# A change to a kernel

A Trainium2 kernel in raw Bass. Each change is traced through the code before it is run; then its result is given, and at the end why.

## The inputs

From the reference program:

~~~python
D_MODEL = 1024
BATCH = 1
SEQ = 256
DEPTH = 2
D_MIX = 2 * D_MODEL
CONV_WIDTH = 4
EPS = 1e-6
N_ADA = 6
SSD_INNER = D_MIX // 2
SSD_HEADDIM = 64
SSD_HEADS = SSD_INNER // SSD_HEADDIM
SSD_GROUPS = 2
SSD_HPG = SSD_HEADS // SSD_GROUPS
SSD_STATE = 128
SSD_CHUNK = 128
SSD_CONV_DIM = SSD_INNER + 2 * SSD_GROUPS * SSD_STATE
HG_WIDTH = D_MIX // 4
HG_EXPAND = 128
HG_HEADS = HG_WIDTH // HG_EXPAND
HG_CHUNK = 64
LRU_WIDTH = D_MIX // 4
LRU_BLOCKS = 8
LRU_BLOCK_W = LRU_WIDTH // LRU_BLOCKS
LRU_C = 8.0
N_EXPERTS = 64
TOP_K = 8
N_EXPERT_GROUPS = 8
E_PER_GROUP = N_EXPERTS // N_EXPERT_GROUPS
TOPK_GROUPS = 4
D_EXPERT = 256
D_SHARED = 256
ROUTED_SCALE = 2.5
MASK_SCORE = -1.0e4
MOE_BLOCK = 256
IN_SIZES = (SSD_INNER, SSD_CONV_DIM, SSD_HEADS, HG_WIDTH, HG_WIDTH, HG_WIDTH, HG_WIDTH, LRU_WIDTH, LRU_WIDTH)
IN_SPLITS = tuple(int(s) for s in np.cumsum(IN_SIZES)[:-1])
D_IN = int(sum(IN_SIZES))
kernel_name = 'hybrid_ssd_hgrn2_rglru_moe_adaln'
~~~

The reference program's inputs, by name, type and shape:

~~~text
x: float32 [1, 256, 1024]
c: float32 [1, 1024]
ada_w: float32 [2, 1024, 6144]
ada_b: float32 [2, 6144]
norm_mix_w: float32 [2, 1024]
norm_ffn_w: float32 [2, 1024]
w_in: float32 [2, 1024, 5648]
ssd_conv_w: float32 [2, 4, 1536]
ssd_conv_b: float32 [2, 1536]
ssd_dt_bias: float32 [2, 16]
ssd_a_log: float32 [2, 16]
ssd_d: float32 [2, 16]
ssd_norm_w: float32 [2, 1024]
hg_lower_bounds: float32 [2, 512]
hg_norm_w: float32 [2, 512]
lru_conv_w: float32 [2, 4, 512]
lru_conv_b: float32 [2, 512]
lru_wa: float32 [2, 8, 64, 64]
lru_ba: float32 [2, 512]
lru_wx: float32 [2, 8, 64, 64]
lru_bx: float32 [2, 512]
lru_lambda: float32 [2, 512]
lru_norm_w: float32 [2, 512]
w_out: float32 [2, 2048, 1024]
router_w: float32 [2, 1024, 64]
router_bias: float32 [2, 64]
exp_gate: float32 [2, 64, 1024, 256]
exp_up: float32 [2, 64, 1024, 256]
exp_down: float32 [2, 64, 256, 1024]
sh_gate: float32 [2, 1024, 256]
sh_up: float32 [2, 1024, 256]
sh_down: float32 [2, 256, 1024]
final_norm_w: float32 [1024]
~~~

## The kernel

This version passes the check below. Parts that the changes do not touch are left out, as marked.

~~~python
import concourse.bass as bass
from concourse import mybir
from contextlib import ExitStack
fp32 = mybir.dt.float32
fp32r = mybir.dt.float32r
uint32 = mybir.dt.uint32
ALU = mybir.AluOpType
ACT = mybir.ActivationFunctionType
AXL = mybir.AxisListType
P = 128
L, T, D = 2, 256, 1024
TT = T // P
KD = D // P
EPS = 1e-6
SSD_IN, SSD_HEADS, SSD_HD, SSD_N = 1024, 16, 64, 128
CH_XBC = (SSD_IN + 4 * SSD_N) // P
HG_H = 4
LRU_J = 4
D_IN = 5648
C_Z, C_XBC, C_DT = 0, SSD_IN, SSD_IN + CH_XBC * P
C_HQ = C_DT + SSD_HEADS
C_HF, C_HV, C_HG, C_LG, C_LX = (C_HQ + 512 * i for i in range(1, 6))
KY = 16
E, DE = 64, 256
SCALE = 2.5
NEG = -1.0e30
RING = 9
W_COLS = ([C_XBC + 256 * i for i in range(6)] + [C_DT] + [C_HF, C_HF + 256, C_HQ, C_HQ + 256]
          + [C_Z + 256 * i for i in range(4)] + [C_LX, C_LX + 256, C_HV, C_HV + 256, C_LG, C_LG + 256,
                                                 C_HG, C_HG + 256])
N_W = len(W_COLS)
U_ADA_MIX = 0
U_W = U_ADA_MIX + 12
U_ADA_FFN = U_W + N_W
U_OUT = U_ADA_FFN + 12
U_MOE = U_OUT + 8 + 2
UNITS = U_MOE + 3 * (E + 1)
PADS = (U_OUT + 8, U_OUT + 9)
assert UNITS % RING == 0
(W_XBC, W_DT, W_HF, W_HQ, W_Z, W_LX, W_HV, W_LG, W_HG) = 0, 6, 7, 9, 11, 15, 17, 19, 21
DVE_UNITS = list(range(W_XBC, W_DT + 1)) + [W_LX, W_LX + 1]
W_BANKS = 3
R_CW, R_CB, R_LCW, R_LCB, R_BA, R_BX, R_LAM, R_LNW, R_HNW, R_SNW, R_LB, R_END = (
    0, 48, 60, 76, 80, 84, 88, 92, 96, 100, 108, 116)
LEVELS = 8
N_PE = U_OUT + 8
N_X = E + 1
X_IT = 3
def slot_of(u):
    return u % RING
def weight_of(u):
    return 0 if u in PADS else 32 if u >= U_MOE and (u - U_MOE) % 3 < 2 else 16
def filled(u):
    return sum(weight_of(q) for q in range(slot_of(u), u + 1, RING))
def per_layer(s):
    return sum(weight_of(q) for q in range(s, UNITS, RING))
def build(nc, a, out):
    ctx = ExitStack()
    with ctx:
        def sem(name):
            return ctx.enter_context(nc.semaphore(name))
        def sb(name, shape, dt=fp32, stack=ctx):
            return stack.enter_context(nc.sbuf_tensor(name, [P] + shape, dt))
        def bcast(ap, axis, n):
            shape = list(ap.shape)
            shape.insert(axis, n)
            return ap.unsqueeze(axis).broadcast_to(shape)
        ring = sb("ring", [RING, 2048])
        x = sb("x", [TT, D])
        ident = sb("ident", [P])
        tri = sb("tri", [P])
        neg = sb("neg", [P])
        ones = sb("ones", [P])
        lt8 = sb("lt8", [64])
        masks = sb("masks", [LEVELS, P], uint32)
        cact = sb("cact", [KD])
        craw = sb("craw", [KD])
        prow = sb("prow", [P])
# ... lines 79 to 82 left out
        gates = sb("gates", [2, D])
# ... lines 84 to 121 left out
        moe = ExitStack()
        xhi = sb("xhi", [KD, T], fp32r, moe)
        xlo = sb("xlo", [KD, T], fp32r, moe)
        h2T = sb("h2T", [KD, T], stack=moe)
        xn2 = sb("xn2", [TT, D], stack=moe)
        whi = [sb(f"whi{i}", [2048], fp32r, moe) for i in range(3)]
        wlo = [sb(f"wlo{i}", [2048], fp32r, moe) for i in range(3)]
        hTh = sb("hTh", [2, T], fp32r, moe)
        hTl = sb("hTl", [2, T], fp32r, moe)
        sg = sb("sg", [TT, DE], stack=moe)
        h = sb("h", [TT, DE], stack=moe)
        rw = sb("rw", [KD, E], stack=moe)
        sc = sb("sc", [TT, E], stack=moe)
        sel = sb("sel", [TT, E], stack=moe)
        rep = sb("rep", [TT, E], stack=moe)
        wts = sb("wts", [TT, E + 1], stack=moe)
        m8 = sb("m8", [TT, 8, 8], stack=moe)
        gsc = sb("gsc", [TT, 8], stack=moe)
        cmp_ = sb("cmp", [2, TT * 64], stack=moe)
        gm = sb("gm", [2, TT, 8], stack=moe)
        t8 = sb("t8", [TT, 8], stack=moe)
        wsum = sb("wsum", [2, TT], stack=moe)
        tmp2 = sb("tmp2", [512], stack=moe)
        moe.close()
        fin = ExitStack()
        fnw = sb("fnw", [D], stack=fin)
        xo = sb("xo", [TT, D], stack=fin)
        fin.close()
        pb = [ctx.enter_context(nc.psum_tensor(f"pb{i}", [P, 512], fp32)) for i in range(8)]
# ... lines 151 to 153 left out
        slots_taken = sem("slots_taken")
        layer_done = sem("layer_done")
        const_in = sem("const_in")
# ... lines 157 to 162 left out
        S = {n: sem(n) for n in SIGNALS}
        def ring_unit(u):
            return ring[:, slot_of(u), :]
        def wait_unit(eng, l, u, it=0):
            eng.wait_ge(full[slot_of(u)], l * per_layer(slot_of(u)) + filled(u) + it * weight_of(u))
        def wait_pe_unit(eng, l, u):
            eng.wait_ge(pe_unit, l * N_PE + u + 1)
        def wait_split(eng, l, j, n):
            eng.wait_ge(x_lo[j], l * N_X + (N_X + 1) + n)
        block = ctx.enter_context(nc.Block())
        @block.sync
        def _(sp):
            ada = a["ada_w"].rearrange("l (p k) (g c) -> l g p k c", p=P, g=6)
# ... lines 176 to 197 left out
            def pair_unit(l, u, src):
                slot_free(l, u)
                sp.dma_start(ring_unit(u).rearrange("p (k c) -> p k c", k=2), src).then_inc(full[slot_of(u)], 16)
            def expert_units(l, n, it, g, up, down):
                u = U_MOE + 3 * n
                for half in range(2):
                    slot_free(l, u + half, it)
                    dst, c = ring_unit(u + half), 1024 * half
                    sp.dma_start(dst[:, 0:1024], g[:, c:c + 1024]).then_inc(full[slot_of(u + half)], 16)
                    sp.dma_start(dst[:, 1024:2048], up[:, c:c + 1024]).then_inc(full[slot_of(u + half)], 16)
                slot_free(l, u + 2, it)
                sp.dma_start(ring_unit(u + 2).rearrange("p (k c) -> p k c", k=2),
                             down).then_inc(full[slot_of(u + 2)], 16)
            def routed(l, n, it=0):
                e = l * E + X_IT * it + (n - 1)
                expert_units(l, n, it, gate_w[e], up_w[e], down_w[e])
            for j in range(3):
                sp.sem_inc(x_lo[j], N_X)
            with sp.Fori(0, L) as l:
                for q in range(12):
# ... lines 218 to 231 left out
                    for n in range(1, X_IT + 1):
                        routed(l, n, it)
                routed(l, E)
            sp.wait_ge(fin_dve, 5)
            sp.dma_start(out.rearrange("b (t p) d -> p (b t) d", p=P), xo[:, :, :]).then_inc(out_sem, 16)
            sp.wait_ge(out_sem, 16)
        @block.scalar
        def _(act):
            A = nc.scalar.activation
            for i, t in enumerate((ident, tri, neg, ones)):
                act.dma_start(t[:, :], a["consts"][:, P * i:P * i + P]).then_inc(const_in, 16)
            act.dma_start(lt8[:, :], a["consts"][:, 4 * P:4 * P + 64]).then_inc(const_in, 16)
            act.dma_start(masks[:, :, :], a["masks"].rearrange("p (l t) -> p l t", l=LEVELS)).then_inc(const_in, 16)
            act.dma_start(craw[:, :], a["c"].rearrange("b (p k) -> (b p) k", p=P)).then_inc(const_in, 16)
            act.dma_start(x[:, :, :], a["x"].rearrange("b (t p) d -> p (b t) d", p=P)).then_inc(const_in, 16)
            act.wait_ge(const_in, 16 * 8)
            A(cact[:, :], craw[:, :], ACT.Silu).then_inc(silu_c, 1)
            def small_params(l):
                rows = [(R_CW, 48, a["ssd_conv_w"][l].rearrange("w (c p) -> (w c) p", p=P)),
                        (R_CB, 12, a["ssd_conv_b"][l].rearrange("(c p) -> c p", p=P)),
                        (R_LCW, 16, a["lru_conv_w"][l].rearrange("w (c p) -> (w c) p", p=P))]
                rows += [(r, n, a[k][l].rearrange("(c p) -> c p", p=P)) for r, n, k in (
                    (R_LCB, 4, "lru_conv_b"), (R_BA, 4, "lru_ba"), (R_BX, 4, "lru_bx"), (R_LAM, 4, "lru_lambda"),
                    (R_LNW, 4, "lru_norm_w"), (R_HNW, 4, "hg_norm_w"), (R_SNW, 8, "ssd_norm_w"))]
                rows.append((R_LB, 4 * L, a["hg_lower_bounds"].rearrange("l (c p) -> (l c) p", p=P)))
                for r, n, src in rows:
                    act.dma_start(prow[r:r + n, :], src).then_inc(S["rows_in"], 16)
                ab = a["ada_b"].rearrange("l (g p k) -> l g p k", g=6, p=P)
                for i, src in enumerate((a["norm_mix_w"][l].rearrange("(p k) -> p k", p=P),
                                         a["norm_ffn_w"][l].rearrange("(p k) -> p k", p=P),
                                         ab[l, 0], ab[l, 1], ab[l, 3], ab[l, 4])):
                    act.dma_start(colp[:, i, :], src).then_inc(S["cols_in"], 16)
                for i in range(2):
                    act.dma_start(gates[:, i, :], a["ada_b"][l, (3 * i + 2) * D:(3 * i + 3) * D]
                                  .partition_broadcast(P)).then_inc(S["cols_in"], 16)
                for i, k in enumerate(("ssd_dt_bias", "ssd_a_log", "ssd_d")):
                    act.dma_start(hb[:, i, :], a[k][l].partition_broadcast(P)).then_inc(S["cols_in"], 16)
                act.dma_start(rbias[:, :], a["router_bias"][l].partition_broadcast(P)).then_inc(S["cols_in"], 16)
                act.wait_ge(S["bd_zero"], 1)
                for i, k in enumerate(("lru_wa", "lru_wx")):
                    w = a[k][l].rearrange("(j b) i o -> b i j o", b=2)
                    for b in range(2):
                        act.dma_start(bd[64 * b:64 * b + 64, i, :, 64 * b:64 * b + 64], w[b]).then_inc(S["bd_in"], 16)
# ... lines 275 to 277 left out
                act.wait_ge(done, TT)
                A(ss[:, 2:4], ss[:, 0:2], ACT.Sqrt, scale=1.0 / D, bias=eps[:, :]).then_inc(root, 1)
            def split_hi(l, j, n, n0, it):
                u = U_MOE + 3 * n0 + j
                wait_unit(act, l, u, it)
                if not (isinstance(n, int) and n == 0):
                    act.wait_ge(S[f"x_used{j}"], n)
                A(whi[j][:, :], ring_unit(u), ACT.Copy).then_inc(S[f"x_hi{j}"], 1)
            def silu_gate(n):
                act.wait_ge(S["x_used1"], n + 1)
                for t in range(TT):
                    A(sg[:, t, :], pb[4 + t][:, 0:DE], ACT.Silu).then_inc(S["silu_g"], 1)
            def hidden_hi(n):
                act.wait_ge(S["h_turned"], n + 1)
                A(hTh[:, :, :], pb[6][:, :].rearrange("p (k t) -> p k t", k=2), ACT.Copy).then_inc(S["h_hi"], 1)
            act.wait_ge(eps_ready, 1)
            with act.Fori(0, L) as l:
# ... lines 295 to 393 left out
                for j in range(4):
                    act.wait_ge(S["h2_ready"], 2 * j + 2)
                    A(xhi[:, 2 * j:2 * j + 2, :], h2T[:, 2 * j:2 * j + 2, :], ACT.Copy).then_inc(S["x_hi"], 1)
                act.wait_ge(S["logits"], 1)
                A(sc[:, :, :], pb[7][:, 0:TT * E], ACT.Sigmoid).then_inc(S["scores"], 1)
                split_hi(l, 0, 0, 0, 0)
                split_hi(l, 1, 0, 0, 0)
                split_hi(l, 0, 1, 1, 0)
                def expert_step(n, n0, it, last=False):
                    silu_gate(n - 1)
                    split_hi(l, 1, n, n0, it)
                    split_hi(l, 2, n - 1, n0 - 1, it)
                    hidden_hi(n - 1)
                    if not last:
                        split_hi(l, 0, n + 1, n0 + 1, it)
                expert_step(1, 1, 0)
                for r in range(1, X_IT):
                    expert_step(1 + r, 1 + r, 0)
                with act.Fori(1, E // X_IT) as it:
                    for r in range(X_IT):
                        expert_step(X_IT * it + 1 + r, 1 + r, it)
                expert_step(E, E, 0, last=True)
                silu_gate(E)
                split_hi(l, 2, E, E, 0)
                hidden_hi(E)
                act.sem_inc(S["end_act"], 1)
                act.wait_ge(layer_done, l + 1)
            act.dma_start(fnw[:, :], a["final_norm_w"].partition_broadcast(P)).then_inc(fin_in, 16)
            for t in range(TT):
# ... lines 423 to 426 left out
        def _(dve):
            V = nc.vector
            order = [0]
            def link(ins):
                order[0] += 1
                ins.then_inc(S["dve_order"], 1)
                dve.wait_ge(S["dve_order"], order[0])
            def own(ins, s, value):
                ins.then_inc(s, 1)
                dve.wait_ge(s, value)
# ... lines 437 to 466 left out
            def split_lo(l, j, n, n0, it):
                dve.wait_ge(S[f"x_hi{j}"], n + 1)
                V.tensor_tensor(wlo[j][:, :], ring_unit(U_MOE + 3 * n0 + j), whi[j][:, :].bitcast(fp32),
                                ALU.subtract).then_inc(x_lo[j], 1)
            def hidden(n):
                dve.wait_ge(S["silu_g"], TT * n + TT)
                for t in range(TT):
                    V.scalar_tensor_tensor(h[:, t, :], sg[:, t, :], wts[:, t, n:n + 1] if isinstance(n, int)
                                           else wts[:, t, bass.ds(n, 1)], pb[4 + t][:, DE:2 * DE],
                                           ALU.mult, ALU.mult).then_inc(S["h_ready"], 1)
            def hidden_lo(n):
                dve.wait_ge(S["h_hi"], n + 1)
                V.tensor_tensor(hTl[:, :, :], pb[6][:, :].rearrange("p (k t) -> p k t", k=2), hTh[:, :, :].bitcast(fp32),
                                ALU.subtract).then_inc(S["h_lo"], 1)
            V.memset(eps[:, :], EPS).then_inc(eps_ready, 1)
            dve.wait_ge(const_in, 16 * 8)
            with dve.Fori(0, L) as l:
                order[0] = 0
                V.memset(bd[:, :, :, :], 0.0).then_inc(S["bd_zero"], 1)
# ... lines 486 to 610 left out
                        V.tensor_tensor_scan(seg, ones[:, :], seg, 0.0, ALU.mult, ALU.add).then_inc(S["dve_order"], 1)
# ... lines 612 to 615 left out
                        V.tensor_copy(buf[i], src).then_inc(S["dve_order"], 1)
# ... lines 617 to 698 left out
                for j in range(4):
                    dve.wait_ge(S["x_hi"], j + 1)
                    V.tensor_tensor(xlo[:, 2 * j:2 * j + 2, :], h2T[:, 2 * j:2 * j + 2, :],
                                    xhi[:, 2 * j:2 * j + 2, :].bitcast(fp32), ALU.subtract).then_inc(S["x_lo"], 1)
                split_lo(l, 0, 0, 0, 0)
                split_lo(l, 1, 0, 0, 0)
                split_lo(l, 0, 1, 1, 0)
                dve.wait_ge(S["scores"], 1)
                link(V.tensor_tensor(sel[:, :, :], sc[:, :, :], bcast(rbias[:, :], 1, TT), ALU.add))
                for t in range(TT):
# ... lines 709 to 726 left out
                for t in range(TT):
                    link(V.max(t8[:, t, :], sel[:, t, :]))
                    link(V.match_replace(rep[:, t, :], in_to_replace=t8[:, t, :], in_values=sel[:, t, :], imm_value=-3.0e4))
                link(V.tensor_tensor(rep[:, :, :], rep[:, :, :], sel[:, :, :], ALU.not_equal))
                link(V.tensor_tensor(rep[:, :, :], rep[:, :, :], sc[:, :, :], ALU.mult))
                link(V.tensor_reduce(wsum[:, 0, :], rep[:, :, :], AXL.X, ALU.add))
                link(V.reciprocal(wsum[:, 1, :], wsum[:, 0, :]))
                for t in range(TT):
                    link(V.tensor_scalar(wts[:, t, 1:E + 1], rep[:, t, :], wsum[:, 1, t:t + 1], SCALE, ALU.mult, ALU.mult))
                link(V.memset(wts[:, :, 0:1], 1.0))
                def expert_step(n, n0, it, last=False):
                    hidden(n - 1)
                    split_lo(l, 1, n, n0, it)
                    split_lo(l, 2, n - 1, n0 - 1, it)
                    hidden_lo(n - 1)
                    if not last:
                        split_lo(l, 0, n + 1, n0 + 1, it)
                for r in range(X_IT):
                    expert_step(1 + r, 1 + r, 0)
                with dve.Fori(1, E // X_IT) as it:
                    for r in range(X_IT):
                        expert_step(X_IT * it + 1 + r, 1 + r, it)
                expert_step(E, E, 0, last=True)
                hidden(E)
                split_lo(l, 2, E, E, 0)
                hidden_lo(E)
                dve.wait_ge(S["gates_f"], 2)
                dve.wait_ge(S["x_used2"], N_X)
                for i in range(4):
                    t, half = divmod(i, 2)
                    cols = slice(512 * half, 512 * half + 512)
                    link(V.tensor_tensor(tmp2[:, :], pb[i][:, :], gates[:, 1, cols], ALU.mult))
                    link(V.tensor_tensor(x[:, t, cols], x[:, t, cols], tmp2[:, :], ALU.add))
                dve.wait_ge(S["end_pe"], 1)
                dve.wait_ge(S["end_act"], 1)
                for s in S.values():
                    dve.sem_clear(s)
                dve.sem_inc(layer_done, 1)
            dve.wait_ge(fin_sq, TT + 1)
# ... lines 766 to 774 left out
        def _(pe):
            M, TR = nc.tensor.matmul, nc.tensor.transpose
# ... lines 777 to 834 left out
                            w = ring_unit(u)[:, 256 * k + P * c:256 * k + P * c + P]
                            ins = M(bank[:, T * c:T * c + T], w, hT[:, k, :], start=k == 0, stop=k == KD - 1)
                ins.then_inc(pe_unit, 1)
            def gate_up(l, n, half):
                wait_split(pe, l, half, n)
                wh, wl = (w[half][:, :].rearrange("p (g k c) -> p g k c", g=2, k=4) for w in (whi, wlo))
                for k in range(4):
                    for t in range(TT):
                        xs = slice(P * t, P * t + P)
                        kk = 4 * half + k
                        first, last = half == 0 and k == 0, half == 1 and k == 3
                        bank = pb[4 + t][:, :]
                        M(bank, xhi[:, kk, xs], wh[:, :, k, :], start=first, stop=False)
                        M(bank, xhi[:, kk, xs], wl[:, :, k, :], start=False, stop=False)
                        ins = M(bank, xlo[:, kk, xs], wh[:, :, k, :], start=False, stop=last)
                ins.then_inc(S[f"x_used{half}"], 1)
            def turn_hidden(n):
                pe.wait_ge(S["h_ready"], TT * n + TT)
                for hc in range(2):
                    for t in range(TT):
                        ins = TR(pb[6][:, T * hc + P * t:T * hc + P * t + P], h[:, t, P * hc:P * hc + P], ident[:, :])
                ins.then_inc(S["h_turned"], 1)
            def down(l, n, first=False, last=False):
                wait_split(pe, l, 2, n)
                pe.wait_ge(S["h_lo"], n + 1)
                wh, wl = (w[2][:, :].rearrange("p (k c) -> p k c", k=2) for w in (whi, wlo))
                for hc in range(2):
                    for t in range(TT):
                        for half in range(2):
                            ts, cs = slice(P * t, P * t + P), slice(512 * half, 512 * half + 512)
                            acc = pb[2 * t + half][:, :]
                            M(acc, hTh[:, hc, ts], wh[:, hc, cs], start=first and hc == 0, stop=False)
                            M(acc, hTh[:, hc, ts], wl[:, hc, cs], start=False, stop=False)
                            ins = M(acc, hTl[:, hc, ts], wh[:, hc, cs], start=False, stop=last and hc == 1)
                ins.then_inc(S["x_used2"], 1)
            pe.wait_ge(const_in, 16 * 8)
            pe.wait_ge(silu_c, 1)
            with pe.Fori(0, L) as l:
                pe.wait_ge(S["rows_in"], 16 * 11)
                TR(pb[1][:, 0:R_END], prow[0:R_END, :], ident[0:R_END, 0:R_END]).then_inc(S["params_turned"], 1)
                pe.wait_ge(S["cols_in"], 16 * 12)
                ada(l, U_ADA_MIX, pb[0], (pb[2], pb[3]))
# ... lines 877 to 1040 left out
                        ins = M(pb[7][:, E * t:E * t + E], h2T[:, k, chunk(t)], rw[:, k, :], start=k == 0, stop=k == KD - 1)
                ins.then_inc(S["logits"], 1)
                pe.wait_ge(S["x_lo"], 4)
                gate_up(l, 0, 0)
                gate_up(l, 0, 1)
                def expert_step(n, first=False):
                    pe.wait_ge(S["h_ready"], TT * n)
                    gate_up(l, n, 0)
                    turn_hidden(n - 1)
                    gate_up(l, n, 1)
                    down(l, n - 1, first=first)
                for n in range(1, X_IT + 1):
                    expert_step(n, first=n == 1)
                with pe.Fori(1, E // X_IT) as it:
                    for r in range(X_IT):
                        expert_step(X_IT * it + 1 + r)
                expert_step(E)
                turn_hidden(E)
                down(l, E, last=True)
                pe.sem_inc(S["end_pe"], 1)
                pe.wait_ge(layer_done, l + 1)
SIGNALS = """rows_in cols_in bd_zero bd_in params_turned pcol modc_s modc ss_mix root_mix xn_ready h_chunks hT_ready
    gates_m gates_f lb_in lb_exp lam_in lam_exp lam_ln lruc_ready conv xbc_ready conv_lx w_act
    dt_in dt_exp dt_ln a_ready acum_done dec_in dec eacum k_ready cb_done cb_ready btok_done btok_ready
    xs_turned xh_ready xdt_ready xdec_ready st_done st_ready diff_done diff_sub diff_exp m_ready ydiag yoff
    y_taken yoff_taken y_gated y_sq y_root y_norm y_turned yT_ready logf lev_in lev_exp lev_ready att_done att_taken
    cross_done cross_ready o_done o_sq o_sum o_root gate_mm gate_sig lru_tanh lru_exp lru_w lru_sqrt lru_y lru_sq
    lru_sum lru_root x_mid router_in ss_ffn root_ffn xn2_ready h2_chunks h2_ready x_hi x_lo logits scores
    x_hi0 x_hi1 x_hi2 x_used0 x_used1 x_used2 silu_g h_ready h_turned h_hi h_lo dve_order end_pe end_act""".split()
def kernel(**inputs):
    import numpy as np
    import concourse.bacc as bacc
    from concourse.bass_utils import run_bass_kernel_spmd
    i = np.arange(P)
    part, col = i[:, None], i[None, :]
    consts = np.concatenate([
        (part == col).astype(np.float32),
        (part <= col).astype(np.float32),
        np.where(col < part, np.float32(NEG), np.float32(0)),
        np.ones((P, P), np.float32),
        np.broadcast_to((np.arange(8)[None, :] < np.arange(8)[:, None]).astype(np.float32).reshape(1, 64), (P, 64)),
    ], axis=1)
    masks = [part == col]
    for level in range(1, LEVELS):
        m = 1 << (level - 1)
# ... lines 1086 to 1091 left out
    aps = {k[3:]: nc.dram_tensor(k, v.shape, mybir.dt.from_np(v.dtype), kind="ExternalInput").ap()
           for k, v in arrays.items()}
    out = nc.dram_tensor("out", (1, T, D), fp32, kind="ExternalOutput").ap()
# ... lines 1095 to 1098 left out
~~~

## The check

Each version is built for the chip and then run in the instruction-level simulator with its race detector on. The run must end, and the outputs must be finite and agree with the reference within bounds. A version can fail by a data race, a semaphore race, a deadlock, NaN or inf, wrong values, a read of memory that it has not written, or a refusal by the build. The simulator fills memory that was never written with NaN and refuses most reads of bytes that still belong to an earlier tile. The race detector takes semaphore waits and drains, with what follows from them, as order. Queue order serves between TensorE's matmuls and transposes, except in the row-tile case below; on another engine it does not order a compute instruction's write after an earlier compute instruction's read, whatever the distance. It also counts as data races, when nothing orders them, two engines on one PSUM bank and 32-partition quadrant, reads included; two matmuls from different row tiles of one tiling mode into one bank and quadrant; and two Pool instructions in which different Q7 cores both read or both write the same 16 partitions, the cores being counted from each operand's start partition. A wait on an engine's compute instruction covers its earlier compute instructions. Most reads of SBUF or PSUM bytes last written under another tensor's name are refused, padding included.

## Change 1, to the kernel above

~~~diff
--- before.py
+++ after.py
@@ -45,6 +45,7 @@
 LEVELS = 8
 N_PE = U_OUT + 8
 N_X = E + 1
+SLOTS = P
 X_IT = 3
 def slot_of(u):
     return u % RING
@@ -72,6 +73,7 @@
         neg = sb("neg", [P])
         ones = sb("ones", [P])
         lt8 = sb("lt8", [64])
+        iota = sb("iota", [SLOTS])
         masks = sb("masks", [LEVELS, P], uint32)
         cact = sb("cact", [KD])
         craw = sb("craw", [KD])
@@ -123,7 +125,9 @@
         xhi = sb("xhi", [KD, T], fp32r, moe)
         xlo = sb("xlo", [KD, T], fp32r, moe)
         h2T = sb("h2T", [KD, T], stack=moe)
-        xn2 = sb("xn2", [TT, D], stack=moe)
+        before = ExitStack()
+        xn2 = sb("xn2", [TT, D], stack=before)
+        before.close()
         whi = [sb(f"whi{i}", [2048], fp32r, moe) for i in range(3)]
         wlo = [sb(f"wlo{i}", [2048], fp32r, moe) for i in range(3)]
         hTh = sb("hTh", [2, T], fp32r, moe)
@@ -134,7 +138,19 @@
         sc = sb("sc", [TT, E], stack=moe)
         sel = sb("sel", [TT, E], stack=moe)
         rep = sb("rep", [TT, E], stack=moe)
-        wts = sb("wts", [TT, E + 1], stack=moe)
+        chosen = sb("chosen", [TT, E], stack=moe)
+        wts = sb("wts", [TT, E + 2], stack=moe)
+        place = sb("place", [TT, E + 2], stack=moe)
+        place2 = sb("place2", [TT, E + 2], stack=moe)
+        counts = sb("counts", [E + 2], stack=moe)
+        over = sb("over", [1], uint32, moe)
+        xth = sb("xth", [TT, D], fp32r, moe)
+        xtl = sb("xtl", [TT, D], fp32r, moe)
+        pick = sb("pick", [TT, SLOTS], fp32r, moe)
+        put = sb("put", [T], fp32r, moe)
+        hhi = sb("hhi", [DE], fp32r, moe)
+        hlo = sb("hlo", [DE], fp32r, moe)
+        wslot = sb("wslot", [1], stack=moe)
         m8 = sb("m8", [TT, 8, 8], stack=moe)
         gsc = sb("gsc", [TT, 8], stack=moe)
         cmp_ = sb("cmp", [2, TT * 64], stack=moe)
@@ -142,6 +158,7 @@
         t8 = sb("t8", [TT, 8], stack=moe)
         wsum = sb("wsum", [2, TT], stack=moe)
         tmp2 = sb("tmp2", [512], stack=moe)
+        xeh, xel = xhi[:, :, 0:SLOTS], xlo[:, :, 0:SLOTS]
         moe.close()
         fin = ExitStack()
         fnw = sb("fnw", [D], stack=fin)
@@ -169,6 +186,12 @@
             eng.wait_ge(pe_unit, l * N_PE + u + 1)
         def wait_split(eng, l, j, n):
             eng.wait_ge(x_lo[j], l * N_X + (N_X + 1) + n)
+        def overflow_pass(eng, l, expert):
+            eng.wait_ge(S["over"], 1)
+            flag = eng.value_load(over[0:1, 0:1], min_val=0, max_val=1)
+            with eng.If(flag > 0):
+                with eng.Fori(0, E) as e:
+                    expert(l, e)
         block = ctx.enter_context(nc.Block())
         @block.sync
         def _(sp):
@@ -211,6 +234,15 @@
             def routed(l, n, it=0):
                 e = l * E + X_IT * it + (n - 1)
                 expert_units(l, n, it, gate_w[e], up_w[e], down_w[e])
+            def overflow_loads(l, e):
+                sp.wait_ge(S["over_x"], 4 * e + 4)
+                sp.sem_inc(slots_taken, 1)
+                ex = l * E + e
+                for half in range(2):
+                    c = 1024 * half
+                    sp.dma_start(ring[:, half, 0:1024], gate_w[ex][:, c:c + 1024]).then_inc(S["over_full"], 16)
+                    sp.dma_start(ring[:, half, 1024:2048], up_w[ex][:, c:c + 1024]).then_inc(S["over_full"], 16)
+                sp.dma_start(ring[:, 2, :].rearrange("p (k c) -> p k c", k=2), down_w[ex]).then_inc(S["over_full"], 16)
             for j in range(3):
                 sp.sem_inc(x_lo[j], N_X)
             with sp.Fori(0, L) as l:
@@ -232,6 +264,8 @@
                     for n in range(1, X_IT + 1):
                         routed(l, n, it)
                 routed(l, E)
+                overflow_pass(sp, l, overflow_loads)
+                sp.sem_inc(S["end_sp"], 1)
             sp.wait_ge(fin_dve, 5)
             sp.dma_start(out.rearrange("b (t p) d -> p (b t) d", p=P), xo[:, :, :]).then_inc(out_sem, 16)
             sp.wait_ge(out_sem, 16)
@@ -241,10 +275,11 @@
             for i, t in enumerate((ident, tri, neg, ones)):
                 act.dma_start(t[:, :], a["consts"][:, P * i:P * i + P]).then_inc(const_in, 16)
             act.dma_start(lt8[:, :], a["consts"][:, 4 * P:4 * P + 64]).then_inc(const_in, 16)
+            act.dma_start(iota[:, :], a["consts"][:, 4 * P + 64:5 * P + 64]).then_inc(const_in, 16)
             act.dma_start(masks[:, :, :], a["masks"].rearrange("p (l t) -> p l t", l=LEVELS)).then_inc(const_in, 16)
             act.dma_start(craw[:, :], a["c"].rearrange("b (p k) -> (b p) k", p=P)).then_inc(const_in, 16)
             act.dma_start(x[:, :, :], a["x"].rearrange("b (t p) d -> p (b t) d", p=P)).then_inc(const_in, 16)
-            act.wait_ge(const_in, 16 * 8)
+            act.wait_ge(const_in, 16 * 9)
             A(cact[:, :], craw[:, :], ACT.Silu).then_inc(silu_c, 1)
             def small_params(l):
                 rows = [(R_CW, 48, a["ssd_conv_w"][l].rearrange("w (c p) -> (w c) p", p=P)),
@@ -278,17 +313,28 @@
                 act.wait_ge(done, TT)
                 A(ss[:, 2:4], ss[:, 0:2], ACT.Sqrt, scale=1.0 / D, bias=eps[:, :]).then_inc(root, 1)
             def split_hi(l, j, n, n0, it):
-                u = U_MOE + 3 * n0 + j
-                wait_unit(act, l, u, it)
+                wait_unit(act, l, U_MOE + 3 * n0 + j, it)
                 if not (isinstance(n, int) and n == 0):
                     act.wait_ge(S[f"x_used{j}"], n)
-                A(whi[j][:, :], ring_unit(u), ACT.Copy).then_inc(S[f"x_hi{j}"], 1)
-            def silu_gate(n):
+                A(whi[j][:, :], ring_unit(U_MOE + 3 * n0 + j), ACT.Copy).then_inc(S[f"x_hi{j}"], 1)
+            def silu_gate(n, tiles=1):
                 act.wait_ge(S["x_used1"], n + 1)
-                for t in range(TT):
+                for t in range(tiles):
                     A(sg[:, t, :], pb[4 + t][:, 0:DE], ACT.Silu).then_inc(S["silu_g"], 1)
+            def tokens_hi(n, half):
+                act.wait_ge(S["gathered"], 2 * (n - 1) + half + 1)
+                A(xeh[:, 4 * half:4 * half + 4, :], pb[5][:, :].rearrange("p (k s) -> p k s", k=4),
+                  ACT.Copy).then_inc(S["xe_hi"], 1)
+            def put_copy(n):
+                act.wait_ge(S["pick_turned"], n)
+                if not isinstance(n, int) or n > 1:
+                    act.wait_ge(S["h_spread"], n)
+                A(put[:, :], pb[7][:, 0:T], ACT.Copy).then_inc(S["put_ready"], 1)
+            def row_hi(n):
+                act.wait_ge(S["h_ready"], TT + n)
+                A(hhi[:, :], h[:, 0, :], ACT.Copy).then_inc(S["row_hi"], 1)
             def hidden_hi(n):
-                act.wait_ge(S["h_turned"], n + 1)
+                act.wait_ge(S["h_spread"], n + 1)
                 A(hTh[:, :, :], pb[6][:, :].rearrange("p (k t) -> p k t", k=2), ACT.Copy).then_inc(S["h_hi"], 1)
             act.wait_ge(eps_ready, 1)
             with act.Fori(0, L) as l:
@@ -396,26 +442,48 @@
                     A(xhi[:, 2 * j:2 * j + 2, :], h2T[:, 2 * j:2 * j + 2, :], ACT.Copy).then_inc(S["x_hi"], 1)
                 act.wait_ge(S["logits"], 1)
                 A(sc[:, :, :], pb[7][:, 0:TT * E], ACT.Sigmoid).then_inc(S["scores"], 1)
+                for j in range(4):
+                    act.wait_ge(S["rows_turned"], j + 1)
+                    A(xth[:, j // 2, 512 * (j % 2):512 * (j % 2) + 512], pb[j][:, :], ACT.Copy).then_inc(S["xt_hi"], 1)
                 split_hi(l, 0, 0, 0, 0)
                 split_hi(l, 1, 0, 0, 0)
                 split_hi(l, 0, 1, 1, 0)
+                silu_gate(0, TT)
+                tokens_hi(1, 0)
+                tokens_hi(1, 1)
+                split_hi(l, 1, 1, 1, 0)
                 def expert_step(n, n0, it, last=False):
-                    silu_gate(n - 1)
-                    split_hi(l, 1, n, n0, it)
                     split_hi(l, 2, n - 1, n0 - 1, it)
                     hidden_hi(n - 1)
                     if not last:
+                        tokens_hi(n + 1, 0)
+                    put_copy(n)
+                    if not last:
                         split_hi(l, 0, n + 1, n0 + 1, it)
-                expert_step(1, 1, 0)
-                for r in range(1, X_IT):
+                    silu_gate(n)
+                    if not last:
+                        tokens_hi(n + 1, 1)
+                    row_hi(n)
+                    if not last:
+                        split_hi(l, 1, n + 1, n0 + 1, it)
+                for r in range(X_IT):
                     expert_step(1 + r, 1 + r, 0)
                 with act.Fori(1, E // X_IT) as it:
                     for r in range(X_IT):
                         expert_step(X_IT * it + 1 + r, 1 + r, it)
                 expert_step(E, E, 0, last=True)
-                silu_gate(E)
                 split_hi(l, 2, E, E, 0)
                 hidden_hi(E)
+                def overflow(l, e):
+                    act.wait_ge(S["over_pe"], 5 * e + 2)
+                    for half in range(2):
+                        A(h2T[:, 4 * half:4 * half + 4, 0:SLOTS], pb[(5, 7)[half]][:, :].rearrange("p (k s) -> p k s", k=4),
+                          ACT.Copy).then_inc(S["over_act"], 1)
+                    act.wait_ge(S["over_pe"], 5 * e + 3)
+                    A(put[:, :], pb[6][:, 0:T], ACT.Copy).then_inc(S["over_act"], 1)
+                    act.wait_ge(S["over_pe"], 5 * e + 4)
+                    A(sg[:, 0, :], pb[4][:, 0:DE], ACT.Silu).then_inc(S["over_act"], 1)
+                overflow_pass(act, l, overflow)
                 act.sem_inc(S["end_act"], 1)
                 act.wait_ge(layer_done, l + 1)
             act.dma_start(fnw[:, :], a["final_norm_w"].partition_broadcast(P)).then_inc(fin_in, 16)
@@ -469,17 +537,35 @@
                 V.tensor_tensor(wlo[j][:, :], ring_unit(U_MOE + 3 * n0 + j), whi[j][:, :].bitcast(fp32),
                                 ALU.subtract).then_inc(x_lo[j], 1)
             def hidden(n):
-                dve.wait_ge(S["silu_g"], TT * n + TT)
+                dve.wait_ge(S["silu_g"], n + TT)
+                dve.wait_ge(S["wslot"], n)
+                V.scalar_tensor_tensor(h[:, 0, :], sg[:, 0, :], wslot[:, 0:1], pb[4][:, DE:2 * DE],
+                                       ALU.mult, ALU.mult).then_inc(S["h_ready"], 1)
+            def row_lo(n):
+                dve.wait_ge(S["row_hi"], n)
+                dve.wait_ge(S["h_ready"], TT + n)
+                V.tensor_tensor(hlo[:, :], h[:, 0, :], hhi[:, :].bitcast(fp32), ALU.subtract).then_inc(S["row_lo"], 1)
+            def tokens_lo(n, half):
+                dve.wait_ge(S["xe_hi"], 2 * (n - 1) + half + 1)
+                V.tensor_tensor(xel[:, 4 * half:4 * half + 4, :], pb[5][:, :].rearrange("p (k s) -> p k s", k=4),
+                                xeh[:, 4 * half:4 * half + 4, :].bitcast(fp32), ALU.subtract).then_inc(S["xe_lo"], 1)
+            def column(tile, t, n):
+                return tile[:, t, n:n + 1] if isinstance(n, int) else tile[:, t, bass.ds(n, 1)]
+            def make_pick(n):
+                if not isinstance(n, int) or n > 1:
+                    dve.wait_ge(S["pick_turned"], n - 1)
                 for t in range(TT):
-                    V.scalar_tensor_tensor(h[:, t, :], sg[:, t, :], wts[:, t, n:n + 1] if isinstance(n, int)
-                                           else wts[:, t, bass.ds(n, 1)], pb[4 + t][:, DE:2 * DE],
-                                           ALU.mult, ALU.mult).then_inc(S["h_ready"], 1)
+                    V.tensor_scalar(pick[:, t, :], iota[:, :], column(place, t, n), None, ALU.is_equal).then_inc(S["pick"], 1)
+            def slot_weights(n):
+                dve.wait_ge(S["pick_turned"], n)
+                dve.wait_ge(S["h_ready"], TT + n - 1)
+                V.tensor_copy(wslot[:, :], pb[7][:, T:T + 1]).then_inc(S["wslot"], 1)
             def hidden_lo(n):
                 dve.wait_ge(S["h_hi"], n + 1)
                 V.tensor_tensor(hTl[:, :, :], pb[6][:, :].rearrange("p (k t) -> p k t", k=2), hTh[:, :, :].bitcast(fp32),
                                 ALU.subtract).then_inc(S["h_lo"], 1)
             V.memset(eps[:, :], EPS).then_inc(eps_ready, 1)
-            dve.wait_ge(const_in, 16 * 8)
+            dve.wait_ge(const_in, 16 * 9)
             with dve.Fori(0, L) as l:
                 order[0] = 0
                 V.memset(bd[:, :, :, :], 0.0).then_inc(S["bd_zero"], 1)
@@ -700,9 +786,12 @@
                     dve.wait_ge(S["x_hi"], j + 1)
                     V.tensor_tensor(xlo[:, 2 * j:2 * j + 2, :], h2T[:, 2 * j:2 * j + 2, :],
                                     xhi[:, 2 * j:2 * j + 2, :].bitcast(fp32), ALU.subtract).then_inc(S["x_lo"], 1)
+                for j in range(4):
+                    dve.wait_ge(S["xt_hi"], j + 1)
+                    part = (slice(None), j // 2, slice(512 * (j % 2), 512 * (j % 2) + 512))
+                    V.tensor_tensor(xtl[part], pb[j][:, :], xth[part].bitcast(fp32), ALU.subtract).then_inc(S["xt_lo"], 1)
                 split_lo(l, 0, 0, 0, 0)
                 split_lo(l, 1, 0, 0, 0)
-                split_lo(l, 0, 1, 1, 0)
                 dve.wait_ge(S["scores"], 1)
                 link(V.tensor_tensor(sel[:, :, :], sc[:, :, :], bcast(rbias[:, :], 1, TT), ALU.add))
                 for t in range(TT):
@@ -727,27 +816,53 @@
                 for t in range(TT):
                     link(V.max(t8[:, t, :], sel[:, t, :]))
                     link(V.match_replace(rep[:, t, :], in_to_replace=t8[:, t, :], in_values=sel[:, t, :], imm_value=-3.0e4))
-                link(V.tensor_tensor(rep[:, :, :], rep[:, :, :], sel[:, :, :], ALU.not_equal))
-                link(V.tensor_tensor(rep[:, :, :], rep[:, :, :], sc[:, :, :], ALU.mult))
+                own(V.tensor_tensor(chosen[:, :, :], rep[:, :, :], sel[:, :, :], ALU.not_equal), S["chosen"], 1)
+                link(V.tensor_tensor(rep[:, :, :], chosen[:, :, :], sc[:, :, :], ALU.mult))
                 link(V.tensor_reduce(wsum[:, 0, :], rep[:, :, :], AXL.X, ALU.add))
                 link(V.reciprocal(wsum[:, 1, :], wsum[:, 0, :]))
                 for t in range(TT):
-                    link(V.tensor_scalar(wts[:, t, 1:E + 1], rep[:, t, :], wsum[:, 1, t:t + 1], SCALE, ALU.mult, ALU.mult))
-                link(V.memset(wts[:, :, 0:1], 1.0))
+                    V.tensor_scalar(wts[:, t, 1:E + 1], rep[:, t, :], wsum[:, 1, t:t + 1], SCALE, ALU.mult,
+                                    ALU.mult).then_inc(S["wts"], 1)
+                dve.wait_ge(S["placed"], 1)
+                link(V.memset(place[:, :, :], -1.0))
+                link(V.tensor_tensor(place[:, :, 1:E + 1], pb[7][:, 0:TT * E].rearrange("p (t e) -> p t e", t=TT),
+                                     chosen[:, :, :], ALU.mult))
+                link(V.tensor_scalar(place[:, :, 1:E + 1], place[:, :, 1:E + 1], -1.0, None, ALU.add))
+                link(V.tensor_scalar(place2[:, :, :], place[:, :, :], float(-SLOTS), None, ALU.add))
+                link(V.tensor_copy(counts[:, 0:E], pb[7][:, TT * E:(TT + 1) * E]))
+                link(V.tensor_reduce(counts[:, E:E + 1], counts[:, 0:E], AXL.X, ALU.max))
+                link(V.tensor_scalar(counts[:, E + 1:E + 2], counts[:, E:E + 1], SLOTS + 0.5, None, ALU.is_gt))
+                own(V.tensor_copy(over[:, :], counts[:, E + 1:E + 2]), S["over"], 1)
+                make_pick(1)
+                split_lo(l, 0, 1, 1, 0)
+                dve.wait_ge(S["silu_g"], TT)
+                for t in range(TT):
+                    V.tensor_tensor(h[:, t, :], sg[:, t, :], pb[4 + t][:, DE:2 * DE], ALU.mult).then_inc(S["h_ready"], 1)
+                tokens_lo(1, 0)
+                tokens_lo(1, 1)
+                slot_weights(1)
+                make_pick(2)
+                split_lo(l, 1, 1, 1, 0)
                 def expert_step(n, n0, it, last=False):
-                    hidden(n - 1)
-                    split_lo(l, 1, n, n0, it)
                     split_lo(l, 2, n - 1, n0 - 1, it)
                     hidden_lo(n - 1)
                     if not last:
+                        tokens_lo(n + 1, 0)
                         split_lo(l, 0, n + 1, n0 + 1, it)
+                    hidden(n)
+                    if not last:
+                        tokens_lo(n + 1, 1)
+                        slot_weights(n + 1)
+                        make_pick(n + 2)
+                    row_lo(n)
+                    if not last:
+                        split_lo(l, 1, n + 1, n0 + 1, it)
                 for r in range(X_IT):
                     expert_step(1 + r, 1 + r, 0)
                 with dve.Fori(1, E // X_IT) as it:
                     for r in range(X_IT):
                         expert_step(X_IT * it + 1 + r, 1 + r, it)
                 expert_step(E, E, 0, last=True)
-                hidden(E)
                 split_lo(l, 2, E, E, 0)
                 hidden_lo(E)
                 dve.wait_ge(S["gates_f"], 2)
@@ -757,8 +872,31 @@
                     cols = slice(512 * half, 512 * half + 512)
                     link(V.tensor_tensor(tmp2[:, :], pb[i][:, :], gates[:, 1, cols], ALU.mult))
                     link(V.tensor_tensor(x[:, t, cols], x[:, t, cols], tmp2[:, :], ALU.add))
+                def overflow(l, e):
+                    for t in range(TT):
+                        V.tensor_scalar(pick[:, t, :], iota[:, :], place2[:, t, bass.ds(e + 1, 1)], None,
+                                        ALU.is_equal).then_inc(S["over_pick"], 1)
+                    dve.wait_ge(S["over_pe"], 5 * e + 3)
+                    V.tensor_copy(wslot[:, :], pb[6][:, T:T + 1]).then_inc(S["over_dve"], 1)
+                    dve.wait_ge(S["over_act"], 4 * e + 4)
+                    dve.wait_ge(S["over_dve"], 3 * e + 1)
+                    V.scalar_tensor_tensor(h[:, 0, :], sg[:, 0, :], wslot[:, 0:1], pb[4][:, DE:2 * DE], ALU.mult,
+                                           ALU.mult).then_inc(S["over_dve"], 1)
+                    dve.wait_ge(S["over_pe"], 5 * e + 5)
+                    V.tensor_copy(xn2[:, 0, 0:512], pb[6][:, :]).then_inc(S["over_dve"], 1)
+                    dve.wait_ge(S["over_down"], e + 1)
+                    for i in range(4):
+                        t, half = divmod(i, 2)
+                        cols = slice(512 * half, 512 * half + 512)
+                        V.tensor_tensor(xn2[:, 1, cols], pb[i][:, :], gates[:, 1, cols], ALU.mult).then_inc(S["over_prod"], 1)
+                        dve.wait_ge(S["over_prod"], 4 * e + i + 1)
+                        V.tensor_tensor(x[:, t, cols], x[:, t, cols], xn2[:, 1, cols], ALU.add).then_inc(S["over_x"], 1)
+                        dve.wait_ge(S["over_x"], 4 * e + 4 + i + 1)
+                dve.sem_inc(S["over_x"], 4)
+                overflow_pass(dve, l, overflow)
                 dve.wait_ge(S["end_pe"], 1)
                 dve.wait_ge(S["end_act"], 1)
+                dve.wait_ge(S["end_sp"], 1)
                 for s in S.values():
                     dve.sem_clear(s)
                 dve.sem_inc(layer_done, 1)
@@ -835,11 +973,11 @@
                             w = ring_unit(u)[:, 256 * k + P * c:256 * k + P * c + P]
                             ins = M(bank[:, T * c:T * c + T], w, hT[:, k, :], start=k == 0, stop=k == KD - 1)
                 ins.then_inc(pe_unit, 1)
-            def gate_up(l, n, half):
+            def gate_up(l, n, half, tiles=1):
                 wait_split(pe, l, half, n)
                 wh, wl = (w[half][:, :].rearrange("p (g k c) -> p g k c", g=2, k=4) for w in (whi, wlo))
                 for k in range(4):
-                    for t in range(TT):
+                    for t in range(tiles):
                         xs = slice(P * t, P * t + P)
                         kk = 4 * half + k
                         first, last = half == 0 and k == 0, half == 1 and k == 3
@@ -848,12 +986,44 @@
                         M(bank, xhi[:, kk, xs], wl[:, :, k, :], start=False, stop=False)
                         ins = M(bank, xlo[:, kk, xs], wh[:, :, k, :], start=False, stop=last)
                 ins.then_inc(S[f"x_used{half}"], 1)
-            def turn_hidden(n):
-                pe.wait_ge(S["h_ready"], TT * n + TT)
+            def gather_half(bank, half):
+                for k in range(4):
+                    for t in range(TT):
+                        for part in (xth, xtl):
+                            ins = M(bank[:, P * k:P * k + P], part[:, t, P * (4 * half + k):P * (4 * half + k) + P], pick[:, t, :],
+                                    start=t == 0 and part is xth, stop=t == TT - 1 and part is xtl)
+                return ins
+            def gather(n, half):
+                pe.wait_ge(S["pick"], TT * n)
+                if half or not isinstance(n, int) or n > 1:
+                    pe.wait_ge(S["xe_lo"], 2 * (n - 1) + half)
+                gather_half(pb[5], half).then_inc(S["gathered"], 1)
+            def turn_pick(bank, wcol):
+                for t in range(TT):
+                    TR(bank[:, P * t:P * t + P], pick[:, t, :].bitcast(fp32), ident[:, :])
+                for t in range(TT):
+                    ins = M(bank[:, T:T + 1], pick[:, t, :].bitcast(fp32), wcol(t), start=t == 0, stop=t == TT - 1)
+                return ins
+            def turned(n):
+                if not isinstance(n, int) or n > 1:
+                    pe.wait_ge(S["put_ready"], n - 1)
+                    pe.wait_ge(S["wslot"], n - 1)
+                turn_pick(pb[7], lambda t: wts[:, t, n:n + 1] if isinstance(n, int)
+                          else wts[:, t, bass.ds(n, 1)]).then_inc(S["pick_turned"], 1)
+            def turn_hidden():
+                pe.wait_ge(S["h_ready"], TT)
                 for hc in range(2):
                     for t in range(TT):
                         ins = TR(pb[6][:, T * hc + P * t:T * hc + P * t + P], h[:, t, P * hc:P * hc + P], ident[:, :])
-                ins.then_inc(S["h_turned"], 1)
+                ins.then_inc(S["h_spread"], 1)
+            def spread(n):
+                pe.wait_ge(S["row_lo"], n)
+                pe.wait_ge(S["put_ready"], n)
+                for hc in range(2):
+                    for part in (hhi, hlo):
+                        ins = M(pb[6][:, T * hc:T * hc + T], part[:, P * hc:P * hc + P], put[:, :],
+                                start=part is hhi, stop=part is hlo)
+                ins.then_inc(S["h_spread"], 1)
             def down(l, n, first=False, last=False):
                 wait_split(pe, l, 2, n)
                 pe.wait_ge(S["h_lo"], n + 1)
@@ -867,7 +1037,7 @@
                             M(acc, hTh[:, hc, ts], wl[:, hc, cs], start=False, stop=False)
                             ins = M(acc, hTl[:, hc, ts], wh[:, hc, cs], start=False, stop=last and hc == 1)
                 ins.then_inc(S["x_used2"], 1)
-            pe.wait_ge(const_in, 16 * 8)
+            pe.wait_ge(const_in, 16 * 9)
             pe.wait_ge(silu_c, 1)
             with pe.Fori(0, L) as l:
                 pe.wait_ge(S["rows_in"], 16 * 11)
@@ -1041,22 +1211,76 @@
                         ins = M(pb[7][:, E * t:E * t + E], h2T[:, k, chunk(t)], rw[:, k, :], start=k == 0, stop=k == KD - 1)
                 ins.then_inc(S["logits"], 1)
                 pe.wait_ge(S["x_lo"], 4)
-                gate_up(l, 0, 0)
-                gate_up(l, 0, 1)
-                def expert_step(n, first=False):
-                    pe.wait_ge(S["h_ready"], TT * n)
+                for t in range(TT):
+                    for half in range(2):
+                        for k in range(4):
+                            ins = TR(pb[2 * t + half][:, P * k:P * k + P], h2T[:, 4 * half + k, chunk(t)], ident[:, :])
+                        ins.then_inc(S["rows_turned"], 1)
+                gate_up(l, 0, 0, TT)
+                gate_up(l, 0, 1, TT)
+                pe.wait_ge(S["chosen"], 1)
+                M(pb[7][:, 0:E], tri[:, :], chosen[:, 0, :], start=True, stop=True)
+                M(pb[7][:, E:2 * E], tri[:, :], chosen[:, 1, :], start=True, stop=False)
+                M(pb[7][:, E:2 * E], ones[:, :], chosen[:, 0, :], start=False, stop=True)
+                M(pb[7][:, 2 * E:3 * E], ones[:, :], chosen[:, 0, :], start=True, stop=False)
+                M(pb[7][:, 2 * E:3 * E], ones[:, :], chosen[:, 1, :], start=False, stop=True).then_inc(S["placed"], 1)
+                pe.wait_ge(S["wts"], TT)
+                pe.wait_ge(S["over"], 1)
+                pe.wait_ge(S["h_ready"], TT)
+                pe.wait_ge(S["xt_lo"], 4)
+                gather(1, 0)
+                gather(1, 1)
+                turned(1)
+                def expert_step(n, first=False, last=False):
+                    if not (isinstance(n, int) and n == 1):
+                        pe.wait_ge(S["h_ready"], TT + n - 1)
                     gate_up(l, n, 0)
-                    turn_hidden(n - 1)
+                    if first:
+                        turn_hidden()
+                    else:
+                        spread(n - 1)
+                    if not last:
+                        gather(n + 1, 0)
                     gate_up(l, n, 1)
+                    if not last:
+                        gather(n + 1, 1)
+                        turned(n + 1)
                     down(l, n - 1, first=first)
                 for n in range(1, X_IT + 1):
                     expert_step(n, first=n == 1)
                 with pe.Fori(1, E // X_IT) as it:
                     for r in range(X_IT):
                         expert_step(X_IT * it + 1 + r)
-                expert_step(E)
-                turn_hidden(E)
+                expert_step(E, last=True)
+                spread(E)
                 down(l, E, last=True)
+                def overflow(l, e):
+                    pe.wait_ge(S["over_pick"], TT * e + TT)
+                    pe.wait_ge(S["over_x"], 4 * e + 4)
+                    for half in range(2):
+                        gather_half(pb[(5, 7)[half]], half).then_inc(S["over_pe"], 1)
+                    turn_pick(pb[6], lambda t: wts[:, t, bass.ds(e + 1, 1)]).then_inc(S["over_pe"], 1)
+                    pe.wait_ge(S["over_act"], 4 * e + 2)
+                    pe.wait_ge(S["over_full"], 16 * (5 * e + 5))
+                    for k in range(KD):
+                        w = ring[:, k // 4, :].rearrange("p (g k c) -> p g k c", g=2, k=4)
+                        ins = M(pb[4][:, :], h2T[:, k, 0:SLOTS], w[:, :, k % 4, :], start=k == 0, stop=k == KD - 1)
+                    ins.then_inc(S["over_pe"], 1)
+                    pe.wait_ge(S["over_act"], 4 * e + 3)
+                    pe.wait_ge(S["over_dve"], 3 * e + 2)
+                    for hc in range(2):
+                        ins = M(pb[6][:, T * hc:T * hc + T], h[:, 0, P * hc:P * hc + P], put[:, :].bitcast(fp32),
+                                start=True, stop=True)
+                    ins.then_inc(S["over_pe"], 1)
+                    pe.wait_ge(S["over_dve"], 3 * e + 3)
+                    for t in range(TT):
+                        for half in range(2):
+                            for hc in range(2):
+                                ins = M(pb[2 * t + half][:, :], xn2[:, 0, T * hc + P * t:T * hc + P * t + P],
+                                        ring[:, 2, 1024 * hc + 512 * half:1024 * hc + 512 * half + 512],
+                                        start=hc == 0, stop=hc == 1)
+                    ins.then_inc(S["over_down"], 1)
+                overflow_pass(pe, l, overflow)
                 pe.sem_inc(S["end_pe"], 1)
                 pe.wait_ge(layer_done, l + 1)
 SIGNALS = """rows_in cols_in bd_zero bd_in params_turned pcol modc_s modc ss_mix root_mix xn_ready h_chunks hT_ready
@@ -1066,7 +1290,9 @@
     y_taken yoff_taken y_gated y_sq y_root y_norm y_turned yT_ready logf lev_in lev_exp lev_ready att_done att_taken
     cross_done cross_ready o_done o_sq o_sum o_root gate_mm gate_sig lru_tanh lru_exp lru_w lru_sqrt lru_y lru_sq
     lru_sum lru_root x_mid router_in ss_ffn root_ffn xn2_ready h2_chunks h2_ready x_hi x_lo logits scores
-    x_hi0 x_hi1 x_hi2 x_used0 x_used1 x_used2 silu_g h_ready h_turned h_hi h_lo dve_order end_pe end_act""".split()
+    x_hi0 x_hi1 x_hi2 x_used0 x_used1 x_used2 silu_g h_ready h_spread h_hi h_lo
+    rows_turned xt_hi xt_lo chosen placed wts over pick pick_turned put_ready wslot gathered xe_hi xe_lo row_hi row_lo
+    over_x over_full over_pe over_act over_dve over_pick over_down over_prod dve_order end_pe end_act end_sp""".split()
 def kernel(**inputs):
     import numpy as np
     import concourse.bacc as bacc
@@ -1079,6 +1305,7 @@
         np.where(col < part, np.float32(NEG), np.float32(0)),
         np.ones((P, P), np.float32),
         np.broadcast_to((np.arange(8)[None, :] < np.arange(8)[:, None]).astype(np.float32).reshape(1, 64), (P, 64)),
+        np.broadcast_to(i[None, :].astype(np.float32), (P, P)),
     ], axis=1)
     masks = [part == col]
     for level in range(1, LEVELS):
~~~

### Trace

1. Hunks in order.
- Constants and buffers: `SLOTS = P`; `iota`; `xn2` on a stack `before` closed at once, so `whi0` takes its bytes; new `chosen`, `place`, `place2`, `counts`, `over`, `xth`, `xtl`, `pick`, `put`, `hhi`, `hlo`, `wslot`; `wts` has 66 columns; `xeh`/`xel` are views of `xhi`/`xlo`.
- `overflow_pass`: a conditional loop on four engines.
- SP: `overflow_loads` into ring slots 0 to 2, then `end_sp`.
- ACT: ninth constant DMA, `tokens_hi`, `put_copy`, `row_hi`, `xth` copies from pb0-3, reordered step.
- DVE: `xtl`, ranks, pick matrices, slot weights, `hidden` on one tile, `row_lo`, overflow, `end_sp` wait.
- PE: row transposes to pb0-3, rank matmuls in pb7, `gather` in pb5, `turned` in pb7, `spread` in pb6.
- Signals and `consts` grow.

2. Constants. DMAs on `const_in`: four, `lt8`, `iota`, masks, `craw`, `x` = 9. The three printed waits became 16*9. `iota` reads columns 576:704, exactly the appended block. Closed.

3. Space, in bytes. Printed persistent tensors: ring 73728, x 8192, gates 8192, masks 4096, five [P] constants 2560, lt8 256, prow 512, cact and craw 64: 97600. The moe stack: xhi/xlo/h2T 24576, weights 49152, hTh/hTl 4096, sg/h 4096, rw 2048, sc/sel/rep 1536, chosen to `over` 2364, xth/xtl 16384, pick/put/hhi/hlo 4096, wslot 4, the rest 3856: 112208. Sum 209808 against about 212992 (the Trainium skill's SBUF page, 208 KiB usable). Small parameters such as `colp`, `hb`, `rbias` add around 1 to 2 KiB. Whether `bd` (4 KiB) is persistent lies in left-out lines, so the total cannot be formed. A residual risk.

4. Does `whi0` overwrite `xn2` too early? ACT writes `whi0` after `act.wait_ge(S["logits"], 1)`; logits need `h2T`, made from `xn2`. Outside overflow nothing reads `xn2` later in the layer. Closed. The position of `rw` within the moe stack moves down 8 KiB; its loading lines are left out.

5. Row transposes. PE waits `x_lo` 4, which covers earlier ACT and DVE work through `x_hi`. ACT reads pb[j] after `rows_turned` j+1, DVE after `xt_hi` j+1, so the two readers are ordered. `down(0)` writes these banks after `xt_lo` 4. `xth[token, P*k+p] = h2T[p, k, token]`, which gather inverts. Closed.

6. Ranks. `tri` is part <= col, so `tri.T @ chosen` is an inclusive count; tile 1 adds `ones.T @ chosen[0]`. Each `start=True` clears bits over pb7 (the Trainium skill's PSUM page: bits, not data), and each earlier group has finished. DVE gets rank-1 or -1; columns 0 and 65 stay -1. PE rewrites pb7 after `over` 1, which follows DVE's reads. `wts` columns 0 and 65 are never written; `turned` reads 1 to 64 only. `make_pick(65)` reads `place` column 65, which was memset. Closed.

7. Start by hand. DVE posts `pick` 2, splits (0,1), waits `silu_g` 2, posts `h_ready` 2. PE gathers (1,0), waits `xe_lo` 1, gathers (1,1), posts `pick_turned` 1. ACT's `tokens_hi` waits gathered 1 and 2. DVE posts `wslot` 1, then `pick` 4. In step 1 PE runs gate half 0 and `turn_hidden` (`h_spread` 1); gather(2,0) needs pick 4 and `xe_lo` 2; gate half 1 posts `x_used1` 2; gather(2,1) needs `xe_lo` 3; `turned(2)` needs `put_ready` 1 and `wslot` 1. ACT gives `h_hi` 1, `xe_hi` 3, then `put_ready` 1; DVE gives `h_lo` 1, `xe_lo` 3. No cycle.

8. Do ACT and DVE read pb7 together? `put_copy(n)` reads columns 0:256, `slot_weights(n)` column 256, both after `pick_turned` n. ACT first does `tokens_hi(n+1, 0)`, waiting gathered 2n+1; PE needed `pick` 2(n+1), from `make_pick(n+1)`, which follows `slot_weights(n)` on DVE. For n = 64 that call is absent, but `put_copy(64)` waits `h_spread` 64, from `spread(63)`, which needs `row_lo` 63, after `slot_weights(64)`. Ordered in all trips.

9. Middle trip n = 10. `hidden(10)` waits `silu_g` 12: two from expert 0 and ten more. It overwrites `h`: `silu_g` came after `x_used1` 11, after `spread(9)`, which waited `row_lo` 9, so ACT's and DVE's own reads are covered. `sg` is rewritten after PE waited `h_ready` 11. `wslot` is rewritten after `h_ready` 12. `pick` for 12 waits `pick_turned` 11. `put` waits `h_spread` 10, that is `spread(9)`. `hTh` for 10 waits `spread(10)`, behind `down(8)` and `down(9)` on PE. pb6 is rewritten after `h_lo` 10. pb5's readers are sequenced by `xe_hi`, then `xe_lo`.

10. Does gate half 1 read `xlo` chunks 4 to 7 too early? For n < 64, gather(n+1,0) waits `xe_lo` 2n first. For 64, `spread(63)` waits `row_lo` 63, posted after `tokens_lo(64, 1)`. Closed.

11. Last trips and clears. Trips are 1..3, 4..63, 64. Final values: gathered 128, `h_spread` 65, `h_ready` 66, `pick` 130. Nobody waits for `pick` 130, but the later DVE link waits cover those instructions. SP's wait on `over` in layer 1 follows loads that need layer 1's splits, so it follows the clear; `end_sp` orders layer 0. Slot reuse details (`slot_free`) are left out.

12. Operands: the one-column matmul uses fp32 bitcasts; `spread` and `gather` pair fp32r with fp32r; no Pool instruction is added. `over` is written as uint32 and waited on before each `value_load`.

13. Overflow. It runs only when an expert holds more than 128 of 256 tokens (the mean is 32). If it ran in layer 0, SP after its last load would go on to the next layer's slot 0 with no printed wait on the PE's ring reads, a possible race. SP's extra `slots_taken` increments depend on left-out lines. Whether the inputs trigger this is not shown; a count four times the mean is not expected.

14. The ordinary path is ordered and computes the same sum. The riskiest new access is the pair of pb7 readers, closed by `pe.wait_ge(S["pick"], TT * n)`, with `row_lo` on the last trip. Remaining risks, ranked: the space total, then an overflow actually taken. The forecast is a pass.

Verdict before the run: it passes the check (chance of passing: 75 in 100).

### Result

The version passed the check.

## Why change 1 passed

A near version failed with a semaphore race:

~~~text
SemaphoreRace: DVE (I-2455) clears semaphore 230:over from 1 to 0 and is not ordered after SP (I-760)'s wait for it >= 1, which this update can make false again: on hardware the wait may pass before that, after it, or never.
~~~

From that version to this one:

~~~diff
--- before.py
+++ after.py
@@ -266,4 +266,5 @@
                 routed(l, E)
                 overflow_pass(sp, l, overflow_loads)
+                sp.sem_inc(S["end_sp"], 1)
             sp.wait_ge(fin_dve, 5)
             sp.dma_start(out.rearrange("b (t p) d -> p (b t) d", p=P), xo[:, :, :]).then_inc(out_sem, 16)
@@ -896,4 +897,5 @@
                 dve.wait_ge(S["end_pe"], 1)
                 dve.wait_ge(S["end_act"], 1)
+                dve.wait_ge(S["end_sp"], 1)
                 for s in S.values():
                     dve.sem_clear(s)
@@ -1291,5 +1293,5 @@
     x_hi0 x_hi1 x_hi2 x_used0 x_used1 x_used2 silu_g h_ready h_spread h_hi h_lo
     rows_turned xt_hi xt_lo chosen placed wts over pick pick_turned put_ready wslot gathered xe_hi xe_lo row_hi row_lo
-    over_x over_full over_pe over_act over_dve over_pick over_down over_prod dve_order end_pe end_act""".split()
+    over_x over_full over_pe over_act over_dve over_pick over_down over_prod dve_order end_pe end_act end_sp""".split()
 def kernel(**inputs):
     import numpy as np
~~~

The easiest place to break is the end of a layer. `overflow_pass` makes SP wait on `S["over"]`, one of the signals that DVE clears in `for s in S.values()`. DVE raises `over` itself, but its later clear must also follow SP's wait.

The near version lacks `sp.sem_inc(S["end_sp"], 1)` and DVE's `dve.wait_ge(S["end_sp"], 1)`. Its message names exactly this: DVE (I-2455) clears `over` from 1 to 0, unordered after SP (I-760)'s wait for >= 1. DVE's printed waits on PE and ACT cover `end_pe` and `end_act`, not SP, whose wait comes only after its last `routed(l, E)` issue. A late SP could then find 0.

In the passing version SP increments `end_sp` after `overflow_pass`, in program order after its wait and conditional. DVE clears only after seeing it. The new name in `SIGNALS` creates the semaphore and has it cleared for the next layer.

The deciding rule, from the message: a clear must be ordered after every wait that it can make false again. The data path holds too: pb7's two readers are ordered by `pe.wait_ge(S["pick"], TT * n)` and, in the last trip, by `row_lo` 63.

On a chip. No chip run of this version is shown, and a pass in the simulator leaves that open.

The trace in hindsight. The forecast was right. Step 11 decides the part that the near version tests: "`end_sp` orders layer 0". The same pair serves layer 1's clear as well. Steps 7 to 10 close the bank and buffer reuse, and step 11's final counts recount correctly: `gathered` 128, `h_spread` 65, `h_ready` 66, `pick` 130. 

The pass settles step 3's doubt: 209808 bytes plus the unprinted parameters fit. Step 11's argument about layer 1's loads, and step 13's about slot 0 and `slots_taken`, rest on the left-out `slot_free`. Step 13's view that overflow is not expected is a guess about the inputs. No printed result shows whether that branch was taken, so its possible race stays open.

To carry over. When a change gives another engine its first wait on a semaphore that is cleared every layer, check that this engine signals after that wait and that the clearing engine waits for the signal before the clear.
